# A change to a kernel

A Trainium2 kernel in raw Bass. Each change is traced through the code before it is run; then its result is given, and at the end why.

## The inputs

From the reference program:

~~~python
D_MODEL = 1024
BATCH = 1
SEQ = 256
DEPTH = 2
MIX_WIDTH = D_MODEL
POOL_WIDTH = MIX_WIDTH // 2
POOL_WINDOWS = (2, 4, 8, 16)
POOL_GROUPS = len(POOL_WINDOWS)
POOL_GC = POOL_WIDTH // POOL_GROUPS
N_HEADS = 4
QK_NOPE = 128
QK_ROPE = 64
V_HEAD = 128
QK_HEAD = QK_NOPE + QK_ROPE
MLA_WIDTH = N_HEADS * V_HEAD
Q_LORA = 384
KV_LORA = 256
ROPE_THETA = 10000.0
SOFTMAX_SCALE = 1.0 / math.sqrt(QK_HEAD)
Q_BLOCK = 128
IN_COLS = POOL_WIDTH + Q_LORA + KV_LORA + QK_ROPE
D_FF = 2816
N_SUBLAYERS = 3
EPS = 1e-6
DEPTH_2 = 1
D_MIX = D_MODEL
D_SSM = D_MIX // 2
D_ATTN = D_MIX - D_SSM
SSM_GROUP = 16
N_SSM_GROUPS = D_SSM // SSM_GROUP
SSM_STATE = 64
DT_MIN = 1e-3
DT_MAX = 1e-1
HEAD_DIM = 64
N_HEADS_2 = D_ATTN // HEAD_DIM
MOBA_BLOCK = 256
MOBA_TOPK = 3
Q_CHUNK = 16
D_FF_2 = -(-8 * D_MODEL // (3 * 256)) * 256
RMS_EPS = 1e-6
_first_inputs = second_inputs
_narrow_inputs = second_inputs
_drawn_inputs = setup_inputs
def setup_inputs(seed=0):
    out = dict(first_inputs(seed))
    for name, value in second_inputs(seed + 1).items():
        if name != "x":
            out[name + "_2"] = value
    return out
def setup_inputs(seed=0):
    import zlib
    import numpy as np
    out = dict(_drawn_inputs(seed))
    spreads = {}
    factors = {'q_a_norm': 3.371, 'ssm_a_re_2': 2.887}
    for name, (base, spread) in spreads.items():
        noise = np.random.default_rng([zlib.crc32(name.encode()), seed]).standard_normal(out[name].shape)
        drawn = base * np.exp(spread * noise) if base else spread * noise
        out[name] = __import__('jax').numpy.asarray(drawn.astype(out[name].dtype))
    for name, factor in factors.items():
        out[name] = (out[name] * factor).astype(out[name].dtype)
    return out
~~~

## The kernel

This version passes the check below. Parts that the changes do not touch are left out, as marked.

~~~python
import math
from contextlib import ExitStack
import numpy as np
import concourse.bass as bass
from concourse import mybir
F32 = mybir.dt.float32
F32R = mybir.dt.float32r
I32 = mybir.dt.int32
ALU = mybir.AluOpType
ACT = mybir.ActivationFunctionType
AX = mybir.AxisListType
P = 128
D = 1024
S = 256
TT = S // P
KC = D // P
FF = 2816
FB = FF // P
DEPTH = 2
NFFN = 2 * DEPTH + 1
# ... lines 21 to 23 left out
QCH, KVCH = 3, 2
# ... lines 25 to 38 left out
SLOTS = 3
# ... lines 40 to 42 left out
C_FREQ, C_SIGN, C_ARE, C_AIM, C_DT, C_ID = 0, 1, 2, 18, 34, 50
# ... lines 44 to 49 left out
L_ADA, L_NORM, L_PSC, L_QN, L_KVN, L_N = 0, 72, 96, 100, 103, 105
# ... lines 51 to 56 left out
def split_two_pi(parts, bits):
    rest, out = TWO_PI, []
    for n in range(parts):
        if n == parts - 1:
            out.append(float(np.float32(rest)))
        else:
            scale = 2.0 ** (bits - 1 - math.floor(math.log2(rest)))
# ... lines 64 to 66 left out
class Steps:
    def __init__(self, engine, sem):
        self.engine, self.sem, self.n = engine, sem, 0
    def did(self, instruction):
        instruction.then_inc(self.sem, 1)
        self.n += 1
    def settle(self):
        self.engine.wait_ge(self.sem, self.n)
    def then(self, instruction):
        self.did(instruction)
        self.settle()
def program(nc, x_in, positions, consts, cols, rows, ada, ffn_gu, ffn_dn, mix_w, mix2_w, out):
    ctx = ExitStack()
    with ctx:
        def sem(name):
            return ctx.enter_context(nc.semaphore(name))
        def bank(name):
            return ctx.enter_context(nc.psum_tensor(name, [P, 512], F32))
# ... lines 85 to 87 left out
        xn = sb(ctx, "xn", [P, TT, D])
        sq_x = xn[:, :, :].rearrange("p t d -> p (t d)").rearrange("p (c s) -> p c s", c=KC)
        x_tok = x[:, :, :].rearrange("p c s -> p (c s)").rearrange("p (t d) -> p t d", t=TT)
        hT = sb(ctx, "hT", [P, KC, S])
# ... lines 92 to 96 left out
        dn_hi = sb(ctx, "dn_hi", [P, SLOTS, D], F32R)
        dn_lo = sb(ctx, "dn_lo", [P, SLOTS, D], F32R)
        sb(ctx, "dn_end", [P, 16])
        ring = sb(ctx, "ring", [P, RING, D])
        gate_b = sb(ctx, "gate_b", [P, D])
# ... lines 102 to 111 left out
        ss = sb(ctx, "ss", [P, 4])
        rms = sb(ctx, "rms", [P, 2])
        rstd = sb(ctx, "rstd", [P, 2])
# ... lines 115 to 123 left out
        ident = cst[:, C_ID:C_ID + P]
# ... lines 125 to 156 left out
        act_hi = sb(work, "act_hi", [P, 2, S], F32R)
        act_lo = sb(work, "act_lo", [P, 2, S], F32R)
# ... lines 159 to 188 left out
        v = sb(work, "v", [P, TT, HEADS * P])
        sb(work, "pools_end", [P, (3 * POOLG - 1) * (PADT + S) - HEADS * 384 - TT * HEADS * P])
# ... lines 191 to 200 left out
        v2 = sb(work, "v2", [P, TT, 512])
        near = sb(work, "near", [P, UT, LIFT, P])
        vin = sb(work, "vin", [P, 2, S])
        ysc = sb(work, "ysc", [P, 2, S])
        mc = sb(work, "mc", [P, 2, 2, S])
        y2 = sb(work, "y2", [P, UT, S])
        sq2 = q2
        pm2 = xn[:, :, :].rearrange("p t d -> p (t d)")[:, 0:1536].rearrange("p (h n) -> p h n", h=4)
        pT2 = hT[:, 0:6, :].rearrange("p c s -> p (c s)").rearrange("p (h n) -> p h n", h=4)
        sig = hT[:, 0:UT, :]
        rmax2 = sb(work, "rmax2", [P, HEADS2, 2])
        negm2 = sb(work, "negm2", [P, HEADS2, 2])
        psum2, prec2 = (sp[:, r, :].rearrange("p (t h) -> p t h", t=2) for r in (5, 6))
        work.close()
        pos_i = hT[:, 3, :].bitcast(I32)
        gu_bank = [bank("gu_bank0"), bank("gu_bank1")]
# ... lines 217 to 222 stand in the diff
        ada_loaded = [sem(f"ada_loaded{n}") for n in range(STAGES)]
        mod_step = sem("mod_step")
        gu_loaded = [sem("gu_loaded0"), sem("gu_loaded1")]
        dn_loaded = [sem("dn_loaded0"), sem("dn_loaded1")]
        unit_loaded = [sem(f"unit_loaded{n}") for n in range(RING)]
        wg_loaded, rows_loaded, stored = sem("wg_loaded"), [sem("row_loaded0"), sem("row_loaded1")], sem("stored")
        dve_step, act_step, pool_step = sem("dve_step"), sem("act_step"), sem("pool_step")
        ones_set, c_ready, bbd_done = sem("ones_set"), sem("c_ready"), sem("bbd_done")
        prep_act, prep_args, prep_dve = sem("prep_act"), sem("prep_args"), sem("prep_dve")
        mod_done, gg_done = sem("mod_done"), sem("gg_done")
        x_ready, sq_done, part_done, ss_ps, rms_ready, t_ready = sem("x_ready"), sem("sq_done"), sem("part_done"), sem("ss_ps"), sem("rms_ready"), sem("t_ready")
        fsq_done, fpart_done, fss_ps, fms_ready, frms_ready, xf_ready, xf_ps, x_tok_copied = (
            sem("fsq_done"), sem("fpart_done"), sem("fss_ps"), sem("fms_ready"), sem("frms_ready"), sem("xf_ready"), sem("xf_ps"), sem("x_tok_copied"))
        x_tok_ready, tok_rooted, xn_ready, tr_ready, hT_ready = sem("x_tok_ready"), sem("tok_rooted"), sem("xn_ready"), sem("tr_ready"), sem("hT_ready")
        hT_hi_done, hT_lo_done = sem("hT_hi_done"), sem("hT_lo_done")
        gu_hi_done, gu_lo_done, dn_hi_done, dn_lo_done = sem("gu_hi_done"), sem("gu_lo_done"), sem("dn_hi_done"), sem("dn_lo_done")
        gu1_hi_half = sem("gu1_hi_half")
        gu_ps, silu_done, prod_done, act_hi_done, act_done, dn_used, y_ps = (
            sem("gu_ps"), sem("silu_done"), sem("prod_done"), sem("act_hi_done"), sem("act_done"), sem("dn_used"), sem("y_ps"))
        tile_ps, tile_out, wout_done, mix_done = sem("tile_ps"), sem("tile_out"), sem("wout_done"), sem("mix_done")
        w_hi_done, w_lo_done = sem("w_hi_done"), sem("w_lo_done")
        sq_ready, lat_ss, lat_rooted, lat_done = sem("sq_ready"), sem("lat_ss"), sem("lat_rooted"), sem("lat_done")
        kr_turned, kr_ps, kr_ready, qr_ready, diff_ready = sem("kr_turned"), sem("kr_ps"), sem("kr_ready"), sem("qr_ready"), sem("diff_ready")
        sc_ps, sm_done, negm_ready, p_ready, pn_ready = sem("sc_ps"), sem("sm_done"), sem("negm_ready"), sem("p_ready"), sem("pn_ready")
        lift_ready, win_ps, win_out, near_zero, near_ps, near_out, near_done, u_out = (
            sem("lift_ready"), sem("win_ps"), sem("win_out"), sem("near_zero"), sem("near_ps"), sem("near_out"), sem("near_done"), sem("u_out"))
        bu_ps, bu_used, states_done, c_ps, v_used = sem("bu_ps"), sem("bu_used"), sem("states_done"), sem("c_ps"), sem("v_used")
        gelu_done, glu_ps, sig_done, glu_done, sq2_done, ssm_ss, ssm_rooted, mix2_done = (
            sem("gelu_done"), sem("glu_ps"), sem("sig_done"), sem("glu_done"), sem("sq2_done"), sem("ssm_ss"), sem("ssm_rooted"), sem("mix2_done"))
        sc2_ps, sm2_done, negm2_done, p2_done, pt_ps, pt_out, o_ps, o_done, o_rooted, on_done, ot_ps, kz_zero = (
# ... lines 253 to 258 stand in the diff
        def tok(t):
            return slice(P * t, P * (t + 1))
        def half_block(h):
            return slice(KC * P * h, KC * P * (h + 1))
        def mod_slot(q):
            return pro[:, q, :] if q < STAGES else stage[:, q % STAGES, :]
        def first_col(kind, k):
            return sum(MOD_COLS[a] for a, _ in MOD_ORDER[:MOD_ORDER.index((kind, k))])
        def piece_of(q):
            for kind, k in MOD_ORDER:
                if q < MOD_COLS[kind]:
                    return kind, k, q
                q -= MOD_COLS[kind]
        def summed_at(kind, k):
            return first_col(kind, k) + MOD_COLS[kind]
# ... lines 274 to 276 left out
        def split_used(l, m):
            if m < SPLITS - KC:
                q = ZT + 8
                return tile_ps, TILES * l + [*range(1, ZT + 1), ZT + 3, ZT + 6, q, q + HEADS, q + HEADS + POOLG + TT][m]
# ... lines 281 to 287 left out
                return tile_ps, TILES * DEPTH + 14
            return wout_done, (KC - 1) * DEPTH + m - 15
        def unit_home(m):
            if m < 2:
                return [a[:, 1, 1 - m, :, :].rearrange("p c n -> p (c n)") for a in (gu_hi, gu_lo)]
            slot = (m + 2) % SLOTS
            return dn_hi[:, slot, :], dn_lo[:, slot, :]
        def y_part(dc, mixer):
            if mixer or dc < 4:
                return yb[dc // 2][:, S * (dc % 2):S * (dc % 2 + 1)]
            return (*yb[2:], *tb)[dc - 4][:, 0:S]
        def ss_bank(kt):
            return (tb[1] if kt % 3 == 2 else gu_bank[0])[:, 0:S]
        def bank_full(dc, mixer):
# ... lines 302 to 307 stand in the diff
        NORMS = 3 * DEPTH
        HT_TOK = KC * (NORMS + 1)
        Y_TOK = KC * NORMS
        @block.sync
        def _(sp_):
            def load_gu(g, b):
                sp_.dma_start(raw_gu[:, b, :], ffn_gu[g]).then_inc(gu_loaded[b], 16)
            def load_dn(g, b):
                sp_.dma_start(raw_dn[:, b, :], ffn_dn[g]).then_inc(dn_loaded[b], 16)
            def next_block(base, n, b):
                sp_.wait_ge(gu_lo_done, base + n + 1)
                load_gu(base + n + 2, b)
                sp_.wait_ge(dn_lo_done, base + n + 1)
                load_dn(base + n + 2, b)
# ... lines 322 to 344 left out
            sp_.dma_start(c_row[:, :], rows[0:1].to_broadcast([P, D])).then_inc(c_loaded, 16)
# ... lines 346 to 384 left out
            for n, to in enumerate((row_b, gate_b)):
                sp_.dma_start(to[:, :], rows[n + 1:n + 2].to_broadcast([P, D])).then_inc(rows_loaded[n], 16)
            ffn_loads(4 * FB)
            for t in range(TT):
                for b in range(2):
                    sp_.wait_ge(x_tok_ready, 2 * TT + 2 * t + b + 1)
                    sp_.dma_start(out.rearrange("(t p) d -> p t d", p=P)[:, t, half(b)], x_tok[:, t, half(b)]).then_inc(stored, 16)
            sp_.wait_ge(stored, 16 * 2 * TT)
# ... lines 393 to 432 left out
        def _(pe):
            def sums(kt):
                to = ss_bank(kt)
                if kt and kt % 3 != 2:
                    pe.wait_ge(prod_done, FB * (2 * (kt // 3) + (kt % 3 > 0)) - 1)
                pe.wait_ge(part_done, kt + 1)
                for c in (0, 4, 5, 6, 7):
                    if c:
                        pe.wait_ge(sq_done, KC * kt + c + 1)
# ... lines 442 to 460 left out
            def passes(to, a, b, start, stop):
                pe.matmul(to, a[0], b[0], start=start, stop=False)
                pe.matmul(to, a[0], b[1], start=False, stop=False)
                return pe.matmul(to, a[1], b[0], start=False, stop=stop)
# ... lines 465 to 471 left out
            def by_chunk(kt, targets):
                for c in range(KC):
                    pe.wait_ge(hT_hi_done, KC * kt + c + 1)
                    if c < KC - 1:
                        for to, w, first, _, _ in targets:
                            hi, lo = w(c)
                            pe.matmul(to, hi, hT_hi[:, c, :], start=first and c == 0, stop=False)
                            pe.matmul(to, lo, hT_hi[:, c, :], start=False, stop=False)
                        pe.wait_ge(hT_lo_done, KC * kt + c + 1)
                        for to, w, _, _, _ in targets:
                            pe.matmul(to, w(c)[0], hT_lo[:, c, :], start=False, stop=False)
                    else:
                        pe.wait_ge(hT_lo_done, KC * kt + c + 1)
                        for to, w, _, final, signal in targets:
                            last = passes(to, w(c), (hT_hi[:, c, :], hT_lo[:, c, :]), False, final)
                            if signal is not None:
                                last.then_inc(signal, 1)
            def ffn(f, pair):
                base = FB * f
                def gate_up(n, first=False):
                    b = n % 2
                    if n >= 2:
                        pe.wait_ge(prod_done, base + n - 1)
                    pe.wait_ge(gu_lo_done, base + n + 1)
                    for h in range(2):
                        for c in range(KC):
                            if first and h == 0 and c in HT_STEPS:
                                pe.wait_ge(hT_lo_done, HT_TOK + HT_STEPS.index(c) + 1)
                            last = passes(gu_bank[b][:, S * h:S * (h + 1)], (gu_hi[:, b, h, c, :], gu_lo[:, b, h, c, :]),
                                          (hT_hi[:, c, :], hT_lo[:, c, :]), c == 0, c == KC - 1)
                    last.then_inc(gu_ps, 1)
                def gate_up_first(kt, blocks):
                    for b in blocks:
                        pe.wait_ge(gu_lo_done, base + b + 1)
                    by_chunk(kt, [(gu_bank[b][:, S * h:S * (h + 1)], lambda c, b=b, h=h: (gu_hi[:, b, h, c, :], gu_lo[:, b, h, c, :]), False, h == 1, gu_ps if h else None)
                                  for b in blocks for h in range(2)])
                def hidden_ready(n):
                    pe.wait_ge(dn_lo_done, base + n + 1)
                    pe.wait_ge(act_done, base + n + 1)
                def down_part(n, dc, final=False):
                    b, s = n % 2, n % SLOTS
                    return passes(y_part(dc, False), (dn_hi[:, s, tok(dc)], dn_lo[:, s, tok(dc)]), (act_hi[:, b, :], act_lo[:, b, :]), n == 0 and dc >= 4, final)
                def down(n):
                    hidden_ready(n)
# ... lines 516 to 549 stand in the diff
                    clear(bank_)
                down(0)
                if pair:
                    down(1)
                    gate_up(2)
                for n in range(2 if pair else 1, FB - 3):
                    gate_up(n + 1)
                    down(n)
                gate_up(FB - 2)
                gate_up(FB - 1)
                down(FB - 3)
                hidden_ready(FB - 2)
                for dc in range(3):
                    down_part(FB - 2, dc)
                hidden_ready(FB - 1)
                for dc in range(KC):
                    if dc >= 3:
                        last = down_part(FB - 2, dc)
# ... lines 568 to 573 stand in the diff
                def tile_bank():
                    n = seen[0]
                    seen[0] += 1
                    if n >= 4:
                        pe.wait_ge(tile_out, base + n - 3)
                    return zb[n % 4]
                def z_tile(n):
                    product(tile_bank()[:, 0:S], split_unit(l, n)).then_inc(tile_ps, 1)
                def mean_square(a, chunks):
                    pe.wait_ge(sq_ready, (QCH + KVCH) * l + chunks.stop)
                    for c in chunks:
                        last = pe.matmul(yb[a][:, 0:S], ones[:, :], sq[:, c, :], start=c == chunks.start, stop=c == chunks.stop - 1)
                    last.then_inc(lat_ss, 1)
                tiles = [(tile_bank()[:, 0:S], split_unit(l, n)) for n in range(3)]
                by_chunk(3 * l + 1, [(to, lambda c, w=w: [a[:, tok(c)] for a in w], True, True, tile_ps) for to, w in tiles])
# ... lines 589 to 597 left out
                for n in range(8):
                    to = tile_bank()
                    for c in range(QCH):
# ... lines 601 to 603 left out
                        last = passes(to[:, 0:S], [a[:, tok(piece)] for a in w], latent(c), c == 0, c == QCH - 1)
                    last.then_inc(tile_ps, 1)
                pe.wait_ge(kr_turned, 2 * l + 2)
                pe.matmul(yb[2][:, 0:S], fold, rot[:, 0, 0, :], start=True, stop=True).then_inc(kr_ps, 1)
                w = split_unit(l, ZT + QCH)
                pe.wait_ge(lat_done, 2 * l + 2)
                for n in range(HEADS):
                    to = tile_bank()
                    for c in range(KVCH):
                        last = passes(to[:, 0:S], [a[:, tok(KVCH * n + c)] for a in w], latent(QCH + c), c == 0, c == KVCH - 1)
# ... lines 614 to 616 left out
                for g, sums in enumerate((sumA[:, 0], sumB[:, 0], sumA[:, 2], sumB[:, 2])):
                    to = tile_bank()
                    pe.matmul(to[:, 0:S], ring[:, POOL_UNIT % RING, tok(g)], sums[:, PADT:PADT + S], start=True, stop=True).then_inc(tile_ps, 1)
# ... lines 620 to 659 left out
                def head_out(h, turned_at):
# ... lines 661 to 663 left out
                    pe.matmul(to[:, P:S], v[:, 1, tok(h)], pT[:, h, S:S + P], start=False, stop=True).then_inc(tile_ps, 1)
# ... lines 665 to 679 left out
                for dc in range(KC):
# ... lines 681 to 684 left out
                    w_out_part(KC - 1, w_last, dc, dc % 2 == 1).then_inc(y_ps, 1)
# ... lines 686 to 770 left out
            def scores(h):
# ... lines 772 to 782 left out
                pe.matmul(to[:, S:S + P], ident, tri, start=False, stop=True).then_inc(sc2_ps, 1)
# ... lines 784 to 828 left out
            def pair(stage, p):
# ... lines 830 to 878 left out
            for b in range(2):
                w_out_part(KC - 1, w_last, 0, b).then_inc(y_ps, 1)
            w_out_part(KC - 2, w, 1, 1).then_inc(wout_done, 1)
            for b in range(2):
                w_out_part(KC - 1, w_last, 1, b).then_inc(y_ps, 1)
# ... lines 884 to 886 left out
        def _(act):
            step = Steps(act, act_step)
            eps = tiny[:, 0:1]
            def table(func):
                step.then(act.activation(junk[:, :], eps, func))
            def squares(kt):
                for c in range(KC):
                    if kt:
                        act.wait_ge(x_ready, KC * (kt - 1) + c + 1)
                    else:
                        act.wait_ge(x_loaded, 16)
                    act.activation(sq_x[:, c, :], x[:, c, :], ACT.Square).then_inc(sq_done, 1)
                    if kt == NORMS:
                        act.activation(hT[:, c, :], x[:, c, :], ACT.Square, scale=lc[:, B_FIN + c:B_FIN + c + 1]).then_inc(fsq_done, 1)
            def root(kt):
                act.wait_ge(ss_ps, kt + 1)
                act.activation(rmsT[:, :], ss_bank(kt), ACT.Sqrt, bias=eps, scale=1.0 / D).then_inc(rms_ready, 1)
            def shifted(kt):
                act.wait_ge(mod_done, kt + 1)
                for c in range(KC):
                    act.wait_ge(t_ready, KC * kt + c + 1)
                    act.activation(hT_hi[:, c, :], hT[:, c, :], ACT.Identity, bias=mods[:, KC + c:KC + c + 1]).then_inc(hT_hi_done, 1)
            def tok_norm():
                for t in range(TT):
                    a, b = ss[:, 2 * t:2 * t + 1], ss[:, 2 * t + 1:2 * t + 2]
                    act.wait_ge(x_tok_ready, 2 * t + 1)
                    step.then(act.activation(xn[:, t, half(0)], x_tok[:, t, half(0)], ACT.Square, accum_out=a))
                    step.did(act.activation(a, a, ACT.Identity, bias=eps, scale=1.0 / D))
                    act.wait_ge(x_tok_ready, 2 * t + 2)
                    step.then(act.activation(xn[:, t, half(1)], x_tok[:, t, half(1)], ACT.Square, accum_out=b))
                    act.activation(rms[:, t:t + 1], b, ACT.Sqrt, bias=a, scale=1.0 / D).then_inc(tok_rooted, 1)
            def tok_scaled(gain):
                def hi(n):
                    act.activation(hT_hi[:, ht_step(n), :], hT[:, ht_step(n), :], ACT.Copy).then_inc(hT_hi_done, 1)
# ... lines 921 to 935 left out
            def split_unit(mixer, m, n, used):
# ... lines 937 to 939 left out
                act.activation(unit_home(m)[0], ring[:, n % RING, :], ACT.Copy).then_inc(w_hi_done, 1)
# ... lines 941 to 944 left out
            def split_block0(f):
                act.wait_ge(gu_loaded[0], 8 * FB * f + 16)
                act.activation(gu_hi[:, 0, :, :, :].rearrange("p h c n -> p (h c n)"), raw_gu[:, 0, :], ACT.Copy).then_inc(gu_hi_done, 1)
            def split_block1(f):
                act.wait_ge(gu_loaded[1], 8 * FB * f + 16)
                for h, signal in enumerate((gu1_hi_half, gu_hi_done)):
                    act.activation(gu_hi[:, 1, h, :, :].rearrange("p c n -> p (c n)"), raw_gu[:, 1, half_block(h)], ACT.Copy).then_inc(signal, 1)
            def ffn(f, before_last=None):
                base = FB * f
                def split_gu(n):
# ... lines 955 to 957 left out
                    act.activation(gu_hi[:, b, :, :, :].rearrange("p h c n -> p (h c n)"), raw_gu[:, b, :], ACT.Copy).then_inc(gu_hi_done, 1)
                def split_dn(n):
                    act.wait_ge(dn_loaded[n % 2], 8 * base + 16 * (n // 2) + 16)
                    if n >= SLOTS:
                        act.wait_ge(dn_used, (FB - 1) * f + n - SLOTS + 1)
                    act.activation(dn_hi[:, n % SLOTS, :], raw_dn[:, n % 2, :], ACT.Copy).then_inc(dn_hi_done, 1)
                def silu(n):
# ... lines 965 to 968 left out
                    act.activation(sg[:, b, :], gu_bank[b][:, 0:S], ACT.Silu).then_inc(silu_done, 1)
# ... lines 970 to 982 left out
            def mixer(l):
# ... lines 984 to 990 left out
                def softmax(h):
                    act.wait_ge(negm_ready, HEADS * l + h + 1)
                    for t, part_ in enumerate((slice(0, P), slice(P, P + S))):
                        act.activation(pm[:, h, part_], pm[:, h, part_], ACT.Exp, bias=negm[:, h, t:t + 1], scale=MLA_SCALE,
                                       accum_out=psum_[:, h, t:t + 1]).then_inc(p_ready, 1)
# ... lines 996 to 999 left out
                for n in range(ZT):
                    split(l, n + SLOTS)
                    act.wait_ge(tile_ps, base + n + 1)
                    if n < QCH + KVCH:
                        act.activation(sq[:, n, :], zb[n % 4][:, 0:S], ACT.Square).then_inc(sq_ready, 1)
# ... lines 1005 to 1010 left out
                    if n in (3, 5):
                        a, chunks = ((0, QCH), (1, KVCH))[n // 5]
                        act.wait_ge(lat_ss, 2 * l + a + 1)
                        act.activation(lat_rms[:, a, :], yb[a][:, 0:S], ACT.Sqrt, bias=eps, scale=1.0 / (P * chunks)).then_inc(lat_rooted, 1)
# ... lines 1015 to 1062 left out
            for l in range(DEPTH):
# ... lines 1064 to 1066 left out
                act.wait_ge(dn_used, (FB - 1) * 2 * l + FB - 2)
# ... lines 1068 to 1081 left out
                else:
# ... lines 1083 to 1085 left out
                    act.wait_ge(dn_used, (FB - 1) * (2 * l + 1) + FB - 2)
# ... lines 1087 to 1093 left out
            def input_weights(n):
                act.wait_ge(win_ps, n + 1)
                act.activation(win[:, n % 2, n // 2, :, :].rearrange("p k n -> p (k n)"), yb[n % 4][:, :], ACT.Copy).then_inc(win_out, 1)
# ... lines 1097 to 1100 left out
            act.activation(ma[:, 1, :], ma[:, 0, :], ACT.Sqrt, bias=eps, scale=1.0 / D).then_inc(frms_ready, 1)
            input_weights(2)
            input_weights(3)
            for c in range(KC):
                act.wait_ge(t_ready, KC * NORMS + c + 1)
                act.activation(hT_hi[:, c, :], hT[:, c, :], ACT.Copy).then_inc(hT_hi_done, 1)
            split2(3)
            def tokens_out(n):
                act.wait_ge(xf_ps, 1)
                act.activation(x_tok[:, n // 2, half(n % 2)], yb[n][:, :], ACT.Copy).then_inc(x_tok_copied, 1)
# ... lines 1111 to 1114 left out
            for n in range(12):
                act.wait_ge(tile_ps, base + n + 1)
                src = zb[n if n < 4 else n % 2]
                if n < 4:
                    act.activation(u2[:, n, :].rearrange("p (j m) -> p j m", j=LIFT), by_place(src[:, 0:S]), ACT.Copy).then_inc(u_out, 1)
                    act.wait_ge(u_out, n + 1)
                    act.sem_inc(tile_out, 1)
                elif n < 8:
                    act.activation(q2[:, n % 4, :], src[:, 0:S], ACT.Copy).then_inc(tile_out, 1)
# ... lines 1124 to 1136 left out
                if n == 4:
                    act.wait_ge(near_zero, 1)
                    act.wait_ge(near_ps, 1)
                    for s in range(4):
                        rows_ = slice(32 * s, 32 * s + 32)
                        act.activation(near[rows_, :, :, rows_].rearrange("p u k c -> p (u k) c"),
                                       tb[0][rows_, :].rearrange("p (n c) -> p n c", c=32), ACT.Copy).then_inc(near_out, 1)
# ... lines 1144 to 1148 left out
            def softmax(h):
                act.wait_ge(negm2_done, h + 1)
                for t, part_ in enumerate((slice(0, P), slice(P, P + S))):
                    act.activation(pm2[:, h % 4, part_], head_bank(h)[:, part_], ACT.Exp, bias=negm2[:, h, t:t + 1], scale=HD2 ** -0.5,
                                   accum_out=psum2[:, t, h:h + 1]).then_inc(p2_done, 1)
            def turned_out(h):
# ... lines 1155 to 1157 left out
                act.activation(pT2[:, h % 4, :], head_bank(h)[:, 0:384], ACT.Copy).then_inc(pt_out, 1)
            def pair(stage, p):
# ... lines 1160 to 1167 left out
            for t in range(TT):
                act.wait_ge(tile_ps, base + 13 + t)
                act.activation(v2[:, t, :], zb[t][:, :], ACT.Copy).then_inc(tile_out, 1)
# ... lines 1171 to 1177 left out
            pair(softmax, 3)
            pair(turned_out, 2)
            pair(turned_out, 3)
            split2(18)
            table(ACT.Sqrt)
            for t in range(TT):
                act.wait_ge(o_done, t + 1)
                step.then(act.activation(xn[:, t, 512:1024], xn[:, t, 0:512], ACT.Square, accum_out=ss[:, t:t + 1]))
                act.activation(rms[:, t:t + 1], ss[:, t:t + 1], ACT.Sqrt, bias=eps, scale=1.0 / 512).then_inc(o_rooted, 1)
# ... lines 1187 to 1189 left out
            for e in range(UT):
                act.activation(sig[:, e, :], yb[2 + e // 2][:, S * (e % 2):S * (e % 2 + 1)], ACT.Sigmoid, bias=lc[:, B_GLU + e:B_GLU + e + 1]).then_inc(sig_done, 1)
            for e in range(UT):
                act.wait_ge(glu_done, e + 1)
                act.activation(sq2[:, e, :], sig[:, e, :], ACT.Square).then_inc(sq2_done, 1)
            table(ACT.Sqrt)
# ... lines 1196 to 1198 left out
            act.activation(rmsT[:, :], yb[0][:, 0:S], ACT.Sqrt, bias=eps, scale=1.0 / 512).then_inc(ssm_rooted, 1)
            for m in (21, 22, 23):
                split2(m)
            def post_norm(n, banks):
                for t in range(TT):
                    a, b = ss[:, 2 * t:2 * t + 1], ss[:, 2 * t + 1:2 * t + 2]
                    act.wait_ge(y_ps, Y_TOK + 4 * n + 2 * t + 1)
                    act.activation(xn[:, t, half(0)], banks[2 * t][:, :], ACT.Square, accum_out=a).then_inc(post_sq, 1)
                    act.wait_ge(post_sq, 4 * n + 2 * t + 1)
                    step.did(act.activation(a, a, ACT.Identity, bias=eps, scale=1.0 / D))
                    act.wait_ge(y_ps, Y_TOK + 4 * n + 2 * t + 2)
                    act.activation(xn[:, t, half(1)], banks[2 * t + 1][:, :], ACT.Square, accum_out=b).then_inc(post_sq, 1)
                    act.wait_ge(post_sq, 4 * n + 2 * t + 2)
                    step.settle()
                    act.activation(rms[:, t:t + 1], b, ACT.Sqrt, bias=a, scale=1.0 / D).then_inc(post_rooted, 1)
            split_block0(NFFN - 1)
            split_block1(NFFN - 1)
            post_norm(0, zb)
            tok_norm()
# ... lines 1218 to 1224 stand in the diff
            summing = Steps(dve, mod_step)
            def turn_into(r, r_cos, angle, tmp):
                pi = 3.1415925
                step.then(dve.tensor_scalar(tmp, angle, 1 / TWO_PI, ROUND, ALU.mult, ALU.add))
                step.then(dve.tensor_scalar(tmp, tmp, -ROUND, None, ALU.add))
                for n, piece in enumerate(split_two_pi(4, 9)):
                    step.then(dve.scalar_tensor_tensor(r, tmp, -piece, r if n else angle, ALU.mult, ALU.add))
                step.then(dve.tensor_scalar(r, r, pi, -pi, ALU.min, ALU.max))
                step.then(dve.tensor_scalar(tmp, r, math.pi / 2, -TWO_PI, ALU.is_gt, ALU.mult))
                step.then(dve.scalar_tensor_tensor(r_cos, r, math.pi / 2, tmp, ALU.add, ALU.add))
                return dve.tensor_scalar(r_cos, r_cos, pi, -pi, ALU.min, ALU.max)
            def column(q):
                kind, k, at = piece_of(q)
                if q < PRO:
# ... lines 1239 to 1242 left out
                summing.did(dve.scalar_tensor_tensor(mod_slot(q), mod_slot(q), 1.0, c_row[:, :], ALU.mult, ALU.mult, accum_out=mod_raw[:, k, to:to + 1]))
            def gains(l, m):
# ... lines 1245 to 1247 left out
                step.then(dve.tensor_tensor(mods[:, 0:KC], mod_raw[:, k, 0:KC], lc[:, at:at + KC], ALU.add))
                step.did(dve.scalar_tensor_tensor(gs[:, :], mods[:, 0:KC], 1.0, lc[:, L_NORM + KC * m:L_NORM + KC * m + KC], ALU.add, ALU.mult))
            def shifts(l, m):
                k, at = 3 * l + m, L_ADA + 3 * KC * m + KC
                dve.wait_ge(mod_step, summed_at("m", k))
                dve.tensor_tensor(mods[:, KC:2 * KC], mod_raw[:, k, KC:2 * KC], lc[:, at:at + KC], ALU.add).then_inc(mod_done, 1)
            def gate(l, m):
                k, at = 3 * l + m, L_ADA + 3 * KC * m + 2 * KC
                dve.wait_ge(mod_step, summed_at("g", k))
                step.then(dve.tensor_tensor(gg[:, :], mod_raw[:, k, 2 * KC:3 * KC], lc[:, at:at + KC], ALU.add))
                dve.tensor_scalar(gg[:, :], gg[:, :], 1.0 if m == 1 else 0.5, None, ALU.mult).then_inc(gg_done, 1)
            def partial(kt, n):
                a, b = ((0, 1), (2, 3), (0, 2))[n]
                if n < 2:
                    dve.wait_ge(sq_done, KC * kt + b + 1)
                else:
                    step.settle()
# ... lines 1265 to 1280 left out
            def root(kt):
                dve.wait_ge(rms_ready, kt + 1)
                step.then(dve.reciprocal(rstdT[:, :], rmsT[:, :]))
            def scaled(kt, c, by):
                dve.scalar_tensor_tensor(hT[:, c, :], x[:, c, :], gs[:, c:c + 1], by, ALU.mult, ALU.mult).then_inc(t_ready, 1)
            def shifted_lo(kt, c):
                dve.wait_ge(hT_hi_done, KC * kt + c + 1)
# ... lines 1288 to 1296 left out
            def tok_norm():
                for t in range(TT):
                    dve.wait_ge(tok_rooted, t + 1)
                    step.then(dve.reciprocal(rstd[:, t:t + 1], rms[:, t:t + 1]))
                    for b in range(2):
                        dve.tensor_scalar(xn[:, t, half(b)], x_tok[:, t, half(b)], rstd[:, t:t + 1], None, ALU.mult).then_inc(xn_ready, 1)
            def tok_scaled(gain):
                def whole(j):
                    dve.wait_ge(tr_ready, j + 1)
                    for c in (2 * j, 2 * j + 1):
                        dve.tensor_scalar(hT[:, c, :], yb[j][:, S * (c % 2):S * (c % 2 + 1)], gain[:, c:c + 1], None, ALU.mult).then_inc(hT_ready, 1)
                def lo(n):
                    dve.wait_ge(hT_hi_done, HT_TOK + n + 1)
                    chunks = ht_step(n)
                    dve.tensor_tensor(hT_lo[:, chunks, :], hT[:, chunks, :], hT_hi[:, chunks, :].bitcast(F32), ALU.subtract).then_inc(hT_lo_done, 1)
# ... lines 1312 to 1334 left out
            def ffn(f, pair, beside, before_last, between):
                base = FB * f
                def split_dn(n):
                    dve.wait_ge(dn_hi_done, base + n + 1)
                    dve.tensor_tensor(dn_lo[:, n % SLOTS, :], raw_dn[:, n % 2, :], dn_hi[:, n % SLOTS, :].bitcast(F32), ALU.subtract).then_inc(dn_lo_done, 1)
                def product(n):
                    b = n % 2
                    dve.wait_ge(silu_done, base + n + 1)
                    dve.tensor_tensor(prod[:, b, :], sg[:, b, :], gu_bank[b][:, S:2 * S], ALU.mult).then_inc(prod_done, 1)
                def halves(n):
                    b = n % 2
                    if n >= 2:
                        dve.wait_ge(dn_used, (FB - 1) * f + n - 1)
                    dve.wait_ge(prod_done, base + n + 1)
                    dve.tensor_copy(act_hi[:, b, :], prod[:, b, :]).then_inc(act_hi_done, 1)
                    dve.wait_ge(act_hi_done, base + n + 1)
                    dve.tensor_tensor(act_lo[:, b, :], prod[:, b, :], act_hi[:, b, :].bitcast(F32), ALU.subtract).then_inc(act_done, 1)
# ... lines 1352 to 1371 left out
            def residual(k):
                dve.wait_ge(gg_done, k + 1)
                for c in range(KC):
                    dve.wait_ge(y_ps, KC * k + bank_full(c, k % 3 == 1))
                    dve.scalar_tensor_tensor(x[:, c, :], y_part(c, k % 3 == 1), gg[:, c:c + 1], x[:, c, :], ALU.mult, ALU.add).then_inc(x_ready, 1)
# ... lines 1377 to 1387 left out
            def mixer(l):
# ... lines 1389 to 1395 left out
                def latent(a):
                    first, count, at = ((0, QCH, L_QN), (QCH, KVCH, L_KVN))[a]
# ... lines 1398 to 1411 left out
                def rope_key_out():
                    dve.wait_ge(kr_ps, l + 1)
                    step.settle()
                    for g in range(2):
                        rows_ = slice(64 * g, 64 * g + 64)
                        dve.tensor_copy(krz[rows_, g, :], yb[2][rows_, 0:S]).then_inc(kr_ready, 1)
# ... lines 1418 to 1441 left out
                def masked(h):
                    dve.wait_ge(sc_ps, HEADS * l + h + 1)
                    dve.tensor_tensor(pm[:, h, :], zb[(ZT + 18 + h) % 4][:, 0:384], mask, ALU.add).then_inc(sm_done, 1)
# ... lines 1445 to 1453 left out
                def mixed(c):
                    dve.wait_ge(tile_out, base + (ZT + 8 + HEADS + c + 1 if c < POOLG else TILES - (5, 3, 1, 0)[c - POOLG]))
                    dve.tensor_tensor(hT_lo[:, c, :], hT[:, c, :], hT_hi[:, c, :].bitcast(F32), ALU.subtract).then_inc(mix_done, 1)
# ... lines 1457 to 1507 left out
            turn_into(hT[:, 0, :], hT[:, 1, :], hT[:, 2, :], hT[:, 5, :]).then_inc(prep_args, 1)
# ... lines 1509 to 1604 left out
            def first_beside(l):
                first = first_col("g", 3 * l)
# ... lines 1607 to 1616 left out
            def second_beside(l):
                first = first_col("g", 3 * l + 2)
# ... lines 1619 to 1687 left out
            def mix_lo(c):
                dve.wait_ge(hT_hi_done, KC * NORMS + c + 1)
                dve.tensor_tensor(hT_lo[:, c, :], hT[:, c, :], hT_hi[:, c, :].bitcast(F32), ALU.subtract).then_inc(hT_lo_done, 1)
# ... lines 1691 to 1702 left out
            for n in (2, 3):
                dve.tensor_copy(x_tok[:, n // 2, half(n % 2)], yb[n][:, :]).then_inc(x_tok_copied, 1)
# ... lines 1705 to 1709 left out
            def near_skip():
                for u in range(UT):
                    dve.wait_ge(near_out, 4)
                    dve.scalar_tensor_tensor(near[:, u, 0, :], ident, lc[:, B_SKIP + u:B_SKIP + u + 1], near[:, u, 0, :], ALU.mult, ALU.add).then_inc(near_done, 1)
            def scan(u):
# ... lines 1715 to 1733 left out
                dve.tensor_tensor(mc[:, u % 2, 1, :], ma[:, 1, :], mb[:, 0, :], ALU.add).then_inc(states_done, 1)
# ... lines 1735 to 1761 left out
            for t in range(TT):
                dve.wait_ge(o_rooted, t + 1)
                step.then(dve.reciprocal(rstd[:, t:t + 1], rms[:, t:t + 1]))
                dve.tensor_scalar(xn[:, t, 512:1024], xn[:, t, 0:512], rstd[:, t:t + 1], None, ALU.mult).then_inc(on_done, 1)
            lo(18)
            def mix_halves(c):
                pair = slice(c, c + 2)
                step.then(dve.tensor_copy(hT_hi[:, pair, :], hT[:, pair, :]))
                dve.tensor_tensor(hT_lo[:, pair, :], hT[:, pair, :], hT_hi[:, pair, :].bitcast(F32), ALU.subtract).then_inc(mix2_done, 1)
            for j in range(2):
                dve.wait_ge(ot_ps, j + 1)
                for c in (2 * j, 2 * j + 1):
                    step.did(dve.tensor_scalar(hT[:, UT + c, :], tb[j][:, S * (c % 2):S * (c % 2 + 1)], lc[:, B_ATT + c:B_ATT + c + 1], None, ALU.mult))
                step.settle()
# ... lines 1776 to 1782 left out
            step.then(dve.reciprocal(rstdT[:, :], rmsT[:, :]))
            for j in range(2):
                for c in (2 * j, 2 * j + 1):
                    step.did(dve.scalar_tensor_tensor(hT[:, c, :], sig[:, c, :], lc[:, B_SSM + c:B_SSM + c + 1], rstdT[:, :], ALU.mult, ALU.mult))
                step.settle()
# ... lines 1788 to 1790 left out
            def post_norm(n, row, banks):
                for t in range(TT):
                    for b in range(2):
                        dve.wait_ge(post_sq, 4 * n + 2 * t + b + 1)
                        step.did(dve.tensor_tensor(xn[:, t, half(b)], banks[2 * t + b][:, :], row[:, half(b)], ALU.mult))
                    dve.wait_ge(post_rooted, 2 * n + t + 1)
                    step.then(dve.reciprocal(rstd[:, t:t + 1], rms[:, t:t + 1]))
                    for b in range(2):
                        dve.scalar_tensor_tensor(x_tok[:, t, half(b)], xn[:, t, half(b)], rstd[:, t:t + 1], x_tok[:, t, half(b)], ALU.mult, ALU.add)\
                           .then_inc(x_tok_ready, 1)
            split_block0(NFFN - 1)
            for h in range(2):
                split_block1(NFFN - 1, h)
            dve.wait_ge(rows_loaded[0], 16)
            post_norm(0, row_b, zb)
            tok_norm()
# ... lines 1807 to 1813 stand in the diff
    return np.asarray(v).reshape(-1, P).T
def kernel(**inputs):
    import concourse.bacc as bacc
    from concourse.bass_utils import run_bass_kernel_spmd
    a = {k: np.asarray(v) for k, v in inputs.items()}
    f32 = np.float32
    def ffn_weights(kind):
        first = [a[f"ffn{n}_w_{kind}"][l] for l in range(DEPTH) for n in (1, 2)]
        return [*first, a[f"w_{kind}_2"][0]]
    gu = np.empty((NFFN, FB, P, 2, KC, P), f32)
    dn = np.empty((NFFN, FB, P, D), f32)
    for f, (g, u, d) in enumerate(zip(*map(ffn_weights, ("gate", "up", "down")))):
        gu[f, :, :, 0], gu[f, :, :, 1], dn[f] = tiles_of(g), tiles_of(u), d.reshape(FB, P, D)
    ada = []
    for kind, k in MOD_ORDER:
        l, m = divmod(k, 3)
        w = a["ada_w"][l].T.reshape(9, KC, P, D)
# ... lines 1831 to 1839 left out
    mix = np.zeros((DEPTH, UNITS, P, D), f32)
    for l in range(DEPTH):
        mix[l, :ZT] = tiles_of(a["w_in"][l][:, z_cols]).reshape(ZT, P, D)
        q = a["w_q_b"][l][:, q_cols].reshape(QCH, P, 8, P).transpose(1, 2, 0, 3).reshape(P, QCH, D)
        mix[l, ZT:ZT + QCH] = q.transpose(1, 0, 2)
        kv = a["w_kv_b"][l][:, kv_cols].reshape(KVCH, P, 2, HEADS, P)
        mix[l, ZT + QCH] = kv[:, :, 0].transpose(1, 2, 0, 3).reshape(P, D)
        mix[l, POOL_UNIT + 1] = kv[:, :, 1].transpose(1, 0, 2, 3).reshape(P, D)
        mix[l, POOL_UNIT, :, :512] = a["pool_w"][l].transpose(1, 0, 2).reshape(P, 512)
        mix[l, UNITS - KC:] = a["w_out"][l].reshape(KC, P, D)
    mix = mix.reshape(DEPTH * UNITS, P, D)
    w_in = a["w_in_2"][0]
    mix2 = np.empty((UNITS2 + 2, P, D), f32)
# ... lines 1853 to 1897 left out
~~~

## The check

Each version is built for the chip and then run in the instruction-level simulator with its race detector on. The run must end, and the outputs must be finite and agree with the reference within bounds. A version can fail by a data race, a semaphore race, a deadlock, NaN or inf, wrong values, a read of memory that it has not written, or a refusal by the build. The simulator fills memory that was never written with NaN and refuses most reads of bytes that still belong to an earlier tile. The race detector takes semaphore waits and drains, with what follows from them, as order. Queue order serves between TensorE's matmuls and transposes, except in the row-tile case below; on another engine it does not order a compute instruction's write after an earlier compute instruction's read, whatever the distance. It also counts as data races, when nothing orders them, two engines on one PSUM bank and 32-partition quadrant, reads included; two matmuls from different row tiles of one tiling mode into one bank and quadrant; and two Pool instructions in which different Q7 cores both read or both write the same 16 partitions, the cores being counted from each operand's start partition. A wait on an engine's compute instruction covers its earlier compute instructions. Most reads of SBUF or PSUM bytes last written under another tensor's name are refused, padding included.

## Change 1, to the kernel above

~~~diff
--- before.py
+++ after.py
@@ -217,6 +217,7 @@
         yb = [bank(f"y_bank{n}") for n in range(4)]
         tb = [bank("t_bank0"), bank("t_bank1")]
         zb = [*gu_bank, *tb]
+        y_tok = (gu_bank[0], yb[0], gu_bank[1], yb[1])
         x_loaded, cst_loaded, masks_loaded, pos_loaded, lc_loaded, c_loaded = (
             sem("x_loaded"), sem("cst_loaded"), sem("masks_loaded"), sem("pos_loaded"), sem("lc_loaded"), sem("c_loaded"))
         pro_loaded = [sem(f"pro_loaded{n}") for n in range(PRO)]
@@ -253,6 +254,7 @@
             sem("sc2_ps"), sem("sm2_done"), sem("negm2_done"), sem("p2_done"), sem("pt_ps"), sem("pt_out"), sem("o_ps"), sem("o_done"),
             sem("o_rooted"), sem("on_done"), sem("ot_ps"), sem("kz_zero"))
         post_sq, post_rooted = sem("post_sq"), sem("post_rooted")
+        yt_act, yt_dve, yt_ps = sem("yt_act"), sem("yt_dve"), sem("yt_ps")
         block = ctx.enter_context(nc.Block())
         def half(b):
             return slice(512 * b, 512 * (b + 1))
@@ -302,6 +304,10 @@
             return dc - dc % 2 + 2 if mixer or dc < 4 else dc + 1
         def head_bank(h):
             return (*tb, *yb[:2])[h % 4]
+        def yt_out(c):
+            if c < 4:
+                return (yt_act, yt_dve)[c // 2], 1
+            return (yt_act, yt_dve)[c % 2], c // 2
         HT_STEPS = (0, 1, 2, 4, 6)
         def ht_step(n):
             return slice(HT_STEPS[n], (*HT_STEPS, KC)[n + 1])
@@ -516,34 +522,11 @@
                     for dc in range(KC):
                         last = down_part(n, dc)
                     last.then_inc(dn_used, 1)
-                def tok_part(n, t, h, first=False, final=False):
-                    b, s = n % 2, n % SLOTS
-                    return passes(yb[2 * t + h][:, :], (act_hi[:, b, tok(t)], act_lo[:, b, tok(t)]),
-                                  (dn_hi[:, s, half(h)], dn_lo[:, s, half(h)]), first, final)
-                def tok_down(n):
-                    hidden_ready(n)
-                    for t in range(TT):
-                        for h in range(2):
-                            last = tok_part(n, t, h, n == 0)
-                    last.then_inc(dn_used, 1)
+                kt = 3 * (f // 2) + 2 * (f % 2)
                 if f == NFFN - 1:
                     gate_up(0, True)
-                    for n in range(FB - 1):
-                        gate_up(n + 1)
-                        if n < FB - 2:
-                            tok_down(n)
-                    hidden_ready(FB - 2)
-                    for t, h in ((0, 0), (0, 1), (1, 0)):
-                        tok_part(FB - 2, t, h)
-                    hidden_ready(FB - 1)
-                    for h in range(2):
-                        tok_part(FB - 1, 0, h, final=True).then_inc(y_ps, 1)
-                    tok_part(FB - 2, 1, 1).then_inc(dn_used, 1)
-                    for h in range(2):
-                        tok_part(FB - 1, 1, h, final=True).then_inc(y_ps, 1)
-                    return
-                kt = 3 * (f // 2) + 2 * (f % 2)
-                gate_up_first(kt, range(2 if pair else 1))
+                else:
+                    gate_up_first(kt, range(2 if pair else 1))
                 if not pair:
                     gate_up(1)
                 for bank_ in yb[:2]:
@@ -568,6 +551,17 @@
                         if dc == KC - 1:
                             last.then_inc(dn_used, 1)
                     down_part(FB - 1, dc, dc % 2 == 1 or dc >= 4).then_inc(y_ps, 1)
+                    if f == NFFN - 1 and dc >= 2:
+                        tokens_back(dc - 2)
+                if f == NFFN - 1:
+                    tokens_back(KC - 2)
+                    tokens_back(KC - 1)
+            def tokens_back(c):
+                pe.wait_ge(*yt_out(c))
+                for t in range(TT):
+                    last = pe.transpose(y_tok[2 * t + c // 4][:, tok(c % 4)], hT[:, c, tok(t)], ident)
+                    if c % 4 == 3:
+                        last.then_inc(yt_ps, 1)
             def mixer(l):
                 base = TILES * l
                 seen = [0]
@@ -1218,7 +1212,35 @@
             tok_scaled(lc[:, B_FFN:B_FFN + KC])
             ffn(NFFN - 1)
             table(ACT.Sqrt)
-            post_norm(1, yb)
+            def y_to_sbuf(c):
+                act.wait_ge(y_ps, Y_TOK + 4 + bank_full(c, False))
+                if c == 0:
+                    act.activation(hT[:, 0:2, :].rearrange("p c s -> p (c s)"), yb[0][:, :], ACT.Copy).then_inc(yt_act, 1)
+                else:
+                    act.activation(hT[:, c, :], y_part(c, False), ACT.Copy).then_inc(yt_act, 1)
+            def last_squares(b, t):
+                act.wait_ge(yt_ps, TT * b + t + 1)
+                act.activation(xn[:, t, half(b)], y_tok[2 * t + b][:, :], ACT.Square, accum_out=ss[:, 2 * t + b:2 * t + b + 1]).then_inc(post_sq, 1)
+            def last_root(t):
+                a, b = ss[:, 2 * t:2 * t + 1], ss[:, 2 * t + 1:2 * t + 2]
+                act.wait_ge(post_sq, 4 + TT + t + 1)
+                act.activation(rms[:, t:t + 1], b, ACT.Sqrt, bias=a, scale=1.0 / D).then_inc(post_rooted, 1)
+            def last_means():
+                act.wait_ge(post_sq, 4 + TT)
+                for t in range(TT):
+                    a = ss[:, 2 * t:2 * t + 1]
+                    step.did(act.activation(a, a, ACT.Identity, bias=eps, scale=1.0 / D))
+                step.settle()
+            for c in (0, 4):
+                y_to_sbuf(c)
+            last_squares(0, 0)
+            y_to_sbuf(6)
+            last_squares(0, 1)
+            last_means()
+            last_squares(1, 0)
+            last_root(0)
+            last_squares(1, 1)
+            last_root(1)
         @block.vector
         def _(dve):
             step = Steps(dve, dve_step)
@@ -1807,7 +1829,27 @@
             tok_scaled(lc[:, B_FFN:B_FFN + KC])
             ffn(NFFN - 1, False, lambda n: None, lambda: None, lambda: None)
             dve.wait_ge(rows_loaded[1], 16)
-            post_norm(1, gate_b, yb)
+            def y_to_sbuf(c):
+                dve.wait_ge(y_ps, Y_TOK + 4 + bank_full(c, False))
+                if c == 2:
+                    dve.tensor_copy(hT[:, 2:4, :].rearrange("p c s -> p (c s)"), yb[1][:, :]).then_inc(yt_dve, 1)
+                else:
+                    dve.tensor_copy(hT[:, c, :], y_part(c, False)).then_inc(yt_dve, 1)
+            def last_gains(b, t):
+                dve.wait_ge(post_sq, 4 + TT * b + t + 1)
+                step.did(dve.tensor_tensor(xn[:, t, half(b)], y_tok[2 * t + b][:, :], gate_b[:, half(b)], ALU.mult))
+            for c in (2, 5):
+                y_to_sbuf(c)
+            last_gains(0, 0)
+            y_to_sbuf(7)
+            last_gains(0, 1)
+            for t in range(TT):
+                last_gains(1, t)
+                dve.wait_ge(post_rooted, TT + t + 1)
+                step.then(dve.reciprocal(rstd[:, t:t + 1], rms[:, t:t + 1]))
+                for b in range(2):
+                    dve.scalar_tensor_tensor(x_tok[:, t, half(b)], xn[:, t, half(b)], rstd[:, t:t + 1], x_tok[:, t, half(b)], ALU.mult, ALU.add)\
+                       .then_inc(x_tok_ready, 1)
 def tiles_of(w):
     return w.reshape(KC, P, -1, P).transpose(2, 1, 0, 3)
 def columns(v):
~~~

### Trace

1. The hunks, in order.
- `y_tok` names four existing banks: gu_bank[0], yb[0], gu_bank[1], yb[1].
- Three semaphores are added: `yt_act`, `yt_dve`, `yt_ps`.
- `yt_out(c)` gives the wait for a chunk copied to `hT`.
- PE `ffn`: the token-major path for f = 4 goes. That block now takes the common feature-major path into yb[0..3] and tb[0..1], then `tokens_back`.
- ACT: `post_norm(1, yb)` becomes copies to `hT`, squares, means and roots.
- DVE: `post_norm(1, gate_b, yb)` becomes copies, gains and the final add.

2. Do the PE counts still agree? FB = 22. The new path runs `down(0)`, `down(1..18)`, `down(19)`, giving 20 `dn_used`, and one more at dc = 7, so 21. The removed path gave 20 from `tok_down` plus one. `split_dn` and `halves` use (FB-1)*f, so the count holds. `y_ps` now rises 8 in this block instead of 4. It enters at Y_TOK + 4 = 52, since the printed end of the second mixer gives four.

3. Waits removed on PE: `hidden_ready` for each n, kept in the common path. `gate_up(0, True)` stays and waits for all five `hT_lo_done` steps. `gate_up(1)` follows if `pair` is false. The PE call's argument is left out; DVE passes False and the removed code took gate_up(1) next. Nothing printed contradicts False.

4. Does the later place of down(19) close a cycle? gate_up(21) needs `prod_done` base+20, that is product(19), which needs silu(19) only. halves(20) needs `dn_used` 19, given by down(18). The split of dn 21 needs 21-3+1 = 19, also given. halves(21) needs 20, given by down(19), which is issued after gate_up(21) and does not need block 21's activation. The body of ACT and DVE `ffn` is partly left out but is shared with f = 0..3, which PE runs in this very order.

5. Are the newly used banks free at the start? tb[0], tb[1] were read as zb[2], zb[3] by `post_norm(0, zb)` on ACT and DVE. Those reads precede `x_tok_ready`, `tok_rooted`, `xn_ready`, the transposes, `tr_ready`, `hT_ready`, `hT_hi_done` and `hT_lo_done`, which PE waits for before down(0). The yb[j] reads of `whole(j)` lie on the same chain. down_part(0, dc>=4) passes start=True, so yb[2], yb[3], tb[0], tb[1] start afresh. yb[0] and yb[1] pack two chunks each and rely on `clear(bank_)`. The body of `clear` is left out, so whether its operand is still valid after the second mixer cannot be read here.

6. Feature layout: out = lhsT.T @ rhs with dn[:, tok(dc)] stationary and act moving gives 128 features by 256 tokens. The stored dn is `d.reshape(FB, P, D)` for every f, so the same slices are right for f = 4.

7. Chunk copies, by hand.
- ACT c=0 waits 52+2 = 54, copies the whole of yb[0] (chunks 0, 1) to hT[:, 0:2]; `yt_act` 1.
- DVE c=2 waits 56, copies yb[1] (chunks 2, 3); `yt_dve` 1.
- ACT c=4 waits 57, reads yb[2]; `yt_act` 2.
- DVE c=5 waits 58, reads yb[3]; `yt_dve` 2.
- ACT c=6 waits 59, reads tb[0]; `yt_act` 3.
- DVE c=7 waits 60, reads tb[1]; `yt_dve` 3.
`yt_out` gives (act,1),(act,1),(dve,1),(dve,1),(act,2),(dve,2),(act,3),(dve,3). Each matches. Each copied bank is already complete, and PE is then working in another bank.

8. Could overwriting `hT` race? Its last readers are ACT's hi copies and DVE's lo subtractions. `hT_lo_done` follows both, PE waits for all of it, and `y_ps` comes after, so both engines' writes are ordered, same-engine ones included. Sizes: 2 × 256 = 512 columns, equal to one bank.

9. PE interleave: at dc=2 tokens_back(0) waits `yt_act` 1, which needs y_ps 54 from dc 0 and 1. At dc=4 tokens_back(2) needs `yt_dve` 1, i.e. 56, given at dc=3. At dc=6 tokens_back(4) needs y_ps 57, given at dc=4. At dc=7 tokens_back(5) needs 58. After the loop 6 and 7 need 59 and 60. ACT issues c=6 behind last_squares(0,0), which waits yt_ps 1; tokens_back(3) gave 1 and 2 at dc=5. DVE issues c=7 behind last_gains(0,0), which waits post_sq 5, from last_squares(0,0). No cycle.

10. Do the transposes overwrite live banks? Chunks 0..3 go to gu_bank[0] (t=0) and gu_bank[1] (t=1). `hidden_ready(FB-1)` waited `act_done`, which follows product(21) and silu(21), hence every read of both. Chunks 4..7 go to yb[0] and yb[1], at dc=6 at the earliest. ACT's copy of yb[0] was waited for at tokens_back(0), DVE's of yb[1] at tokens_back(2). Both accumulations had finished by dc=3. The Trainium skill (PSUM page) says a starting write clears bits over its whole bank, not data; each transpose only overwrites its own 128 columns and nothing accumulates there, so neighbours stay. fp32 hT, fp32 `ident` and fp32 banks match in dtype, and rows are a full 128.

11. Reading back: yt_ps counts 1 (gu_bank[0]), 2 (gu_bank[1]), 3 (yb[0]), 4 (yb[1]). last_squares(b,t) waits 2b+t+1 and reads y_tok[2t+b]: (0,0) gu_bank[0] at 1; (0,1) gu_bank[1] at 2; (1,0) yb[0] at 3; (1,1) yb[1] at 4. PE issues nothing more to a bank once its count is given. DVE's gains wait post_sq 5, 6, 7, 8 in that order, after ACT's read of the same bank, so no two engines share one. When DVE reads gu_bank[1], ACT may read yb[0], a different bank.

12. Small buffers: `last_means` waits post_sq 6, covering ss columns 0 and 2, and settles before last_root reads `a`. last_root(0) waits 7, last_root(1) waits 8, so ss columns 1 and 3 are landed. post_rooted had 2 from the first norm; DVE waits 3 and 4. Old reads of ss, rms and rstd lie behind `xn_ready` and PE. mean = (sum_a/D + eps) + sum_b/D, as before.

13. xn: ACT writes each quarter before post_sq, DVE writes it after. `step.then(reciprocal)` settles all earlier gains, both halves of t, and rstd. The four x_tok_ready increments keep the order t, b, reaching 8 as SP awaits. gate_b is behind `rows_loaded[1]`.

14. Python names: `tokens_back` is defined beside `ffn` before `ffn` is called. `kt` is 6 for f = 4 and unused. Three semaphores are unlikely to reach the limit.

15. Weighing: every printed wait and count closes. The riskiest new access is PE's transpose into yb[0] and yb[1], closed by `pe.wait_ge(*yt_out(c))` at chunks 0 and 2. What remains is unseen: `clear`'s operand and PE's `pair`. The forecast is that the version passes.

Verdict before the run: it passes the check (chance of passing: 82 in 100).

### Result

The version passed the check. It also gave the right result on a Trainium2 chip.

## Why change 1 passed

A near version failed with a data race:

~~~text
PsumBankConflict: PSUM bank conflict (core 0): Activation READ(y_bank0) and the earlier DVE READ(y_bank0) both use PSUM bank 2, partitions 0-31, and nothing orders them: the earlier instruction is DVE instruction #1456 and engine Activation is only synchronized with DVE instructions through #1455.
Prior Instruction I-16677 : DVE TensorCopy wait:S[y_ps]>=54 out=[dt.float32@hT_set+256:[[2048, 128], [1, 256]]] in=[dt.float32@y_bank0_set+256:[[512, 128], [1, 256]]]  update:S[yt_odd]++1
[cut]
~~~

From that version to this one (the hunks that bear on the fault; 3 others are left out):

~~~diff
--- before.py
+++ after.py
@@ -1211,5 +1215,8 @@
             def y_to_sbuf(c):
                 act.wait_ge(y_ps, Y_TOK + 4 + bank_full(c, False))
-                act.activation(hT[:, c, :], y_part(c, False), ACT.Copy).then_inc(yt_even, 1)
+                if c == 0:
+                    act.activation(hT[:, 0:2, :].rearrange("p c s -> p (c s)"), yb[0][:, :], ACT.Copy).then_inc(yt_act, 1)
+                else:
+                    act.activation(hT[:, c, :], y_part(c, False), ACT.Copy).then_inc(yt_act, 1)
             def last_squares(b, t):
                 act.wait_ge(yt_ps, TT * b + t + 1)
@@ -1225,5 +1232,5 @@
                     step.did(act.activation(a, a, ACT.Identity, bias=eps, scale=1.0 / D))
                 step.settle()
-            for c in (0, 2, 4):
+            for c in (0, 4):
                 y_to_sbuf(c)
             last_squares(0, 0)
@@ -1825,9 +1832,12 @@
             def y_to_sbuf(c):
                 dve.wait_ge(y_ps, Y_TOK + 4 + bank_full(c, False))
-                dve.tensor_copy(hT[:, c, :], y_part(c, False)).then_inc(yt_odd, 1)
+                if c == 2:
+                    dve.tensor_copy(hT[:, 2:4, :].rearrange("p c s -> p (c s)"), yb[1][:, :]).then_inc(yt_dve, 1)
+                else:
+                    dve.tensor_copy(hT[:, c, :], y_part(c, False)).then_inc(yt_dve, 1)
             def last_gains(b, t):
                 dve.wait_ge(post_sq, 4 + TT * b + t + 1)
                 step.did(dve.tensor_tensor(xn[:, t, half(b)], y_tok[2 * t + b][:, :], gate_b[:, half(b)], ALU.mult))
-            for c in (1, 3, 5):
+            for c in (2, 5):
                 y_to_sbuf(c)
             last_gains(0, 0)
~~~

The easiest place to break is the moment when the packed banks leave PSUM, because `yb[0]` holds chunks 0 and 1 and `yb[1]` holds chunks 2 and 3. The check counts two engines on one bank and 32-partition quadrant as a race when nothing orders them, reads included. The PSUM page measures the same for a ScalarE read with a VectorE read, even at disjoint columns.

In the near version ACT ran `for c in (0, 2, 4)` and DVE ran `for c in (1, 3, 5)`. Chunks 0 and 1 both wait for `y_ps` 54 (48 + 4 + 2) and both lie in `yb[0]`. The message names the DVE copy of `y_bank0_set+256` with `S[y_ps]>=54`. The Activation read is likely the chunk 0 copy, as its instruction is not printed. The same split also put chunks 2 and 3 of `yb[1]` on two engines.

Here ACT's `act.activation(hT[:, 0:2, :].rearrange("p c s -> p (c s)"), yb[0][:, :], ACT.Copy)` takes all of `yb[0]`, and DVE's `dve.tensor_copy(hT[:, 2:4, :].rearrange("p c s -> p (c s)"), yb[1][:, :])` takes all of `yb[1]`. Each later chunk has a bank of its own, so the two engines need no wait between these copies.

The trace in hindsight. The forecast was right. Step 7 decided it by listing ACT on all of `yb[0]` and DVE on all of `yb[1]`. It tested those copies only against PE, and never asked whether ACT and DVE could read one bank together. Step 11 asked that only for the read-back. Step 15 ranked the transposes as riskiest, while the near version failed at the copies.

The recount gives 21 `dn_used`, `y_ps` waits of 54 and 56 to 60, `post_sq` waits 5 to 8 and `post_rooted` waits 3 and 4.

Step 3 (PE's `pair`), step 4 (parts of `ffn` on ACT and DVE) and step 5 (`clear`) rested on left-out lines. The pass shows that none of them breaks this version.

To carry over. When PSUM evacuation is divided between ScalarE and VectorE, map each chunk to its bank and quadrant. Two chunks packed in one bank and 32-partition quadrant need one engine or a wait between the engines, even if both only read disjoint columns.
